# A transformer stack ending in a product-key expert layer

A Trainium2 kernel in Tile, and a series of changes to it. Each change is traced through the code, then its result is given.

Weight matrices whose plan entry sets `split` are streamed in pieces of up to 1024 columns by `Stream`, split into a rounded part `hi` and a remainder `lo`, and multiplied as three products that accumulate in PSUM. Each `b` tile of pool `ps` spans two banks, and four of them cover all eight. In `peer`, `topk` and `weigh` are generators whose steps are interleaved with the weight uses of the surrounding matmuls, and `drain` runs what is left of them. `G[0]` and `G[1]` hold the activated `peer_u` outputs, `weigh` multiplies them by expert weights built from one-hots, and the `peer_v` loop accumulates 128 pieces into the two tiles of `acc`. The framework's dependency tracking orders reads and writes of a tile across engines and reuses a buffer only after the last access to its earlier tile.

## The inputs

The reference program's inputs, by name, type and shape:

~~~text
x: float32 [1, 256, 1024]
meta_tokens: float32 [16, 1024]
norm_g: float32 [2, 6, 1024]
ffn_w_gate: float32 [2, 2, 1024, 2816]
ffn_w_up: float32 [2, 2, 1024, 2816]
ffn_w_down: float32 [2, 2, 2816, 1024]
na_w_qkv: float32 [1, 1024, 3072]
na_b_qkv: float32 [1, 3072]
na_w_o: float32 [1, 1024, 1024]
na_b_o: float32 [1, 1024]
na_rpb: float32 [1, 16, 15, 31]
na_meta_bias: float32 [1, 16, 16]
da_w_qkv: float32 [1, 1024, 3072]
da_w_o: float32 [1, 1024, 1024]
da_lambda: float32 [1, 4, 64]
da_subln_g: float32 [1, 128]
t5_rel_bias: float32 [32, 8]
p_2: float32 [1, 1, 256, 256]
norm_mix_g_2: float32 [1, 1024]
w_in_2: float32 [1, 1024, 1536]
pool_w_2: float32 [1, 4, 128, 128]
pool_b_2: float32 [1, 4, 128]
pool_scale_2: float32 [1, 512]
conv_w_2: float32 [1, 4, 512]
conv_b_2: float32 [1, 512]
gate_a_w_2: float32 [1, 8, 64, 64]
gate_a_b_2: float32 [1, 8, 64]
gate_x_w_2: float32 [1, 8, 64, 64]
gate_x_b_2: float32 [1, 8, 64]
lru_L_2: float32 [1, 512]
w_out_2: float32 [1, 1024, 1024]
norm_mlp_g_2: float32 [1, 1024]
w_up_2: float32 [1, 1024, 4096]
w_down_2: float32 [1, 4096, 1024]
norm_ple_g_2: float32 [1, 1024]
w_ple_gate_2: float32 [1, 1024, 1024]
b_ple_gate_2: float32 [1, 1024]
w_ple_proj_2: float32 [1, 256, 1024]
norm_final_g_2: float32 [1024]
c_3: float32 [1, 1024]
w_ada_3: float32 [1, 1024, 6144]
b_ada_3: float32 [1, 6144]
norm1_g_3: float32 [1, 1024]
w_in_3: float32 [1, 1024, 2304]
conv_w_3: float32 [1, 3, 512]
q_norm_g_3: float32 [1, 64]
k_norm_g_3: float32 [1, 64]
sinks_3: float32 [1, 8]
rel_bias_3: float32 [32, 8]
conv_out_g_3: float32 [1, 512]
attn_out_g_3: float32 [1, 512]
w_out_3: float32 [1, 1024, 1024]
norm2_g_3: float32 [1, 1024]
peer_wq_3: float32 [1, 1024, 2048]
peer_keys_3: float32 [1, 2, 8, 128, 128]
peer_u_3: float32 [1, 16384, 1024]
peer_v_3: float32 [1, 16384, 1024]
~~~

## The kernel

This version passes the check below. Parts that the changes do not touch are left out, as marked.

~~~python
import math
from contextlib import ExitStack
import numpy as np
import concourse.bass as bass
import concourse.tile as tile
from concourse import mybir
from concourse._compat import with_exitstack
FT = mybir.dt.float32
FR = mybir.dt.float32r
I32 = mybir.dt.int32
U32 = mybir.dt.uint32
AF = mybir.ActivationFunctionType
OP = mybir.AluOpType
AX = mybir.AxisListType
PSUM = bass.MemoryType.PSUM
D = 1024
NM = 16
S = 256
T = NM + S
DFF = 2816
NF = DFF // 128
EPS = 1e-6
NEG = -1e30
LAMBDA_INIT = 0.8 - 0.6 * math.exp(-0.3)
GELU_C = math.sqrt(2.0 / math.pi)
class Stream:
    def __init__(self, k, plan, raw, hi, lo, nraw, ahead):
        self.k, self.plan, self.raw, self.hi, self.lo = k, plan, raw, hi, lo
        self.nraw, self.ahead = nraw, ahead
        self.nload = self.nsplit = self.nuse = 0
        self.raws, self.parts = {}, {}
    def load(self):
        if self.nload < len(self.plan):
            name, ap, width, split = self.plan[self.nload]
            t = self.raw.tile([128, 1024], FT, name="raw")
            self.k.nc.sync.dma_start(t[:, :width], ap)
            self.raws[self.nload] = t
            self.nload += 1
    def split(self):
# ... lines 40 to 46 left out
        hi = self.hi.tile([128, 1024], FR, name="hi")
        lo = self.lo.tile([128, 1024], FR, name="lo")
        nc.scalar.activation(hi[:, :width], raw, AF.Copy)
        nc.vector.tensor_tensor(lo[:, :width], raw, hi[:, :width].bitcast(FT), op=OP.subtract)
        self.parts[i] = (hi, lo)
        self.load()
    def use(self, name):
        i = self.nuse
        self.nuse += 1
        assert self.plan[i][0] == name, (self.plan[i][0], name)
        if i == 0:
            for _ in range(self.nraw):
                self.load()
        while self.nsplit <= min(i + self.ahead, len(self.plan) - 1):
            self.split()
        if self.plan[i][3]:
            return self.parts.pop(i)
        return self.raws.pop(i)
    def done(self):
        self.load()
class Kern:
    def __init__(self, ctx, tc, I, cols, upto=3):
        self.tc, self.nc, self.I, self.cols, self.upto = tc, tc.nc, I, cols, upto
        self.ctx = ctx
        self.vt = self.vh = self.v8 = None
        self.bg, self.bgn = None, 1
    def V(self, name, j=0, n=1):
        o = self.cols[name]
        return self.vt[:, o + j:o + j + n]
    def Vh(self, name, j=0, n=1):
        o = self.cols[name]
        return self.vh[:, o + j:o + j + n]
    def V8(self, name, j=0, n=1):
        o = self.cols[name]
        return self.v8[:, o + j:o + j + n]
    def step(self, n=1):
        if self.bg is not None:
            for _ in range(n):
                if next(self.bg, "end") == "end":
                    self.bg = None
                    return
    def drain(self):
        while self.bg is not None:
            self.step()
    def bank(self):
        return self.ps.tile([128, 2, 512], FT, name="b")
    def tt(self, out, a, b, op):
        self.nc.vector.tensor_tensor(out, a, b, op=op)
    def bc(self, ap, n):
        return ap.unsqueeze(1).to_broadcast([ap.shape[0], n, ap.shape[1]])
    def gemm(self, name, KT, groups, N, rhs, evac, after=None):
        nc = self.nc
        for og, g in enumerate(groups):
            if N > 256:
                tiles = [self.bank() for _ in range((g + 1) // 2)]
                outs = [tiles[o // 2][:, o % 2, :N] for o in range(g)]
                pairs = [t[:, :, :N] for t in tiles]
                quad = None
            else:
                t = self.bank()
                quad = t.rearrange("p a (b n) -> p (a b) n", n=256)
                outs = [quad[:, o, :N] for o in range(g)]
                pairs = [quad[:, 2 * i:2 * i + 2, :N] for i in range(g // 2)]
            per = 8 // g
            for kc in range(0, KT, per):
                hi, lo = self.ws.use(name)
                self.step(self.bgn)
                for k2 in range(min(per, KT - kc)):
                    kt = kc + k2
                    xh, xl = rhs(kt)
                    for o in range(g):
                        w = slice((k2 * g + o) * 128, (k2 * g + o + 1) * 128)
                        first = kt == 0 and (N > 256 or o % 2 == 0)
                        last = kt == KT - 1
                        nc.tensor.matmul(outs[o], hi[:, w], xh, start=first, stop=False,
                                         skip_group_check=True)
                        nc.tensor.matmul(outs[o], hi[:, w], xl, start=False, stop=False,
                                         skip_group_check=True)
                        nc.tensor.matmul(outs[o], lo[:, w], xh, start=False, stop=last,
                                         skip_group_check=True)
            if og == 0 and after is not None:
                after()
            evac(og, outs, pairs, quad)
    def rsqrt(self, v, n):
        nc = self.nc
        y = self.small.tile([128, 16], FT, name="rsy")[:, :n]
        a = self.small.tile([128, 16], FT, name="rsa")[:, :n]
# ... lines 134 to 141 left out
        return y
    def ss_add(self, slot, sq, N, first, last):
        for j in range(0, N, 128):
            n = min(128, N - j)
            self.nc.tensor.matmul(slot[:n, 0, j // 128:j // 128 + 1], sq[:, j:j + n],
                                  self.ones[:, 0:1], start=first and j == 0, stop=last,
                                  skip_group_check=True)
    def ss_rows(self, slot, N, scale=1.0 / D):
# ... lines 150 to 161 left out
        for j in range(nt):
            n = min(128, N - 128 * j)
            dg = self.small.tile([128, 128], FT, name="dg", bufs=3)
# ... lines 165 to 168 left out
    def norm_begin(self):
        self.sq = self.sqp.tile([128, 8, T], FT, name="sq")
    def sq_sum(self, N, half=None):
        g = self.nc.gpsimd
        sq = self.sq
# ... lines 174 to 190 left out
    def gcol(self, g, kt):
        return self.V(g[0], g[1] + kt)
    def z_lo(self, p, g, c0, N):
        for kt in (2 * p, 2 * p + 1):
            self.nc.vector.scalar_tensor_tensor(
                self.zl[:, kt, :N], self.h[:, kt, c0:c0 + N], self.gcol(g, kt),
                self.zh[:, kt, :N].bitcast(FT), op0=OP.mult, op1=OP.subtract)
    def z_begin(self):
        self.zh = self.zp.tile([128, 8, T], FR, name="zh")
        self.zl = self.zp.tile([128, 8, T], FR, name="zl")
    def z_after(self, N):
        def after():
            slot = self.bank()
            self.ss_add(slot, self.zsum, N, True, True)
            rb = self.ss_rows(slot, N)
            self.r = self.rp.tile([128, T], FT, name="r")
            self.nc.scalar.activation(self.r[:, :N], rb, AF.Copy)
        return after
    def z_rhs(self, N):
        zh, zl = self.zh, self.zl
        return lambda kt: (zh[:, kt, :N], zl[:, kt, :N])
# ... lines 212 to 218 left out
    def update(self, fg, rb, g, c0, N):
# ... lines 220 to 222 left out
        for p in range(4):
            t = self.tmp.tile([128, 2, T], FT, name="ut")[:, :, :N]
# ... lines 225 to 235 left out
    def proj_post(self, name, KT, rhs, N, gpost, bias=None):
        nc = self.nc
        fg = self.fgp.tile([128, 8, T], FT, name="fg")
        self.norm_begin()
        st = {}
        def evac(og, outs, pairs, quad):
            if og == 1:
                st["slot"] = self.bank()
                self.ss_add(st["slot"], st["s"], N, True, False)
            for o in range(4):
                kt = 4 * og + o
                if bias is None:
                    nc.vector.tensor_scalar(fg[:, kt, :N], outs[o], gpost(kt), None, op0=OP.mult)
                    nc.scalar.activation(self.sq[:, kt, :N], outs[o], AF.Square)
                else:
                    nc.vector.tensor_scalar(fg[:, kt, :N], outs[o], bias(kt), gpost(kt),
                                            op0=OP.add, op1=OP.mult)
                    nc.scalar.activation(self.sq[:, kt, :N], outs[o], AF.Square, bias=bias(kt))
                if og == 1:
                    self.ss_add(st["slot"], self.sq[:, kt, :N], N, False, o == 3)
            if og == 0:
                st["s"] = self.sq_sum(N, 0)
        self.gemm(name, KT, [4, 4], N, rhs, evac)
        return fg, self.ss_rows(st["slot"], N)
    def ffn(self, gu, dn, gpost, gnext, c0, N):
        nc = self.nc
        with self.tc.tile_pool(name=self.nm("act"), bufs=1) as ap, \
                self.tc.tile_pool(name=self.nm("ft"), bufs=2) as fp:
            ah = ap.tile([128, NF, T], FR, name="ah")
            al = ap.tile([128, NF, T], FR, name="al")
            def evac(og, outs, pairs, quad):
                r2 = self.bc(self.r[:, :N], 2)
                t = fp.tile([128, 2, T], FT, name="t")[:, :, :N]
                e = fp.tile([128, 2, T], FT, name="e")[:, :, :N]
                u = fp.tile([128, 2, T], FT, name="u")[:, :, :N]
                self.tt(t, pairs[0], r2, OP.mult)
                nc.scalar.activation(e, t, AF.Tanh, scale=0.5)
                self.tt(u, pairs[1], r2, OP.mult)
                nc.vector.scalar_tensor_tensor(t, e, 1.0, t, op0=OP.add, op1=OP.mult)
                nc.vector.scalar_tensor_tensor(u, t, 0.5, u, op0=OP.mult, op1=OP.mult)
                f = slice(2 * og, 2 * og + 2)
                nc.scalar.activation(ah[:, f, :N], u, AF.Copy)
                self.tt(al[:, f, :N], u, ah[:, f, :N].bitcast(FT), OP.subtract)
# ... lines 279 to 281 left out
    def nm(self, s):
        self.uid = getattr(self, "uid", 0) + 1
        return f"{s}{self.uid}"
# ... lines 285 to 313 left out
    def softmax_scores(self, slot, bias, n=T):
        nc = self.nc
        sl = self.ap2.tile([128, 2, T], FT, name="sl", bufs=3)
        mx = self.small.tile([128, 2], FT, name="mx")
        z = self.small.tile([128, 2], FT, name="z")
# ... lines 319 to 322 left out
        ng = self.small.tile([128, 2], FT, name="ng")
# ... lines 324 to 328 left out
    def probs_t(self, p):
# ... lines 330 to 337 left out
        pt = self.ap2.tile([128, 512], FT, name="pt", bufs=2)
        pm = self.ap2.tile([NM, 256], FT, name="pm", bufs=2)
# ... lines 340 to 342 left out
    def pv(self, out, vn, vm, cols, pt, pm):
        nc = self.nc
        nc.tensor.matmul(out, vn[:, 0, cols], pt[:, 0:256], start=True, stop=False)
        nc.tensor.matmul(out, vn[:, 1, cols], pt[:, 256:512], start=False, stop=False)
        nc.tensor.matmul(out, vm[:, cols], pm, start=False, stop=True)
    def na_attention(self, gnext):
        nc, tc = self.nc, self.tc
        with ExitStack() as st:
            ap = st.enter_context(tc.tile_pool(name=self.nm("na"), bufs=1))
            self.ap2 = st.enter_context(tc.tile_pool(name=self.nm("na2"), bufs=2))
            qkv = [ap.tile([128, 8, T], FT, name=f"qkv{i}") for i in range(3)]
            vn = ap.tile([128, 2, D], FT, name="vn")
            vm = ap.tile([NM, D], FT, name="vm")
            oh = ap.tile([128, 8, T], FR, name="oh")
            ol = ap.tile([128, 8, T], FR, name="ol")
            biases = {}
            def bias(h):
                g = h // 4
                if g not in biases:
                    biases[g] = self.ap2.tile([128, 4, 2, T], FT, name="bias")
                    nc.gpsimd.dma_start(biases[g], self.I["na_bias"][g])
                return biases[g][:, h % 4]
            bias(0)
            mb = ap.tile([NM, 16, NM], FT, name="mb")
            nc.gpsimd.dma_start(mb, self.I["na_mb"])
            def evac(og, outs, pairs, quad):
                w = og // 2
                for i in range(2):
                    t = self.tmp.tile([128, 2, T], FT, name="ut")
                    self.tt(t, pairs[i], self.bc(self.r, 2), OP.mult)
                    for o in range(2):
                        ot = 4 * (og % 2) + 2 * i + o
                        if w == 0:
                            nc.scalar.activation(qkv[0][:, ot], t[:, o], AF.Identity,
                                                 scale=0.125, bias=self.V8("na_b_qkv", ot))
                        else:
                            nc.scalar.activation(qkv[w][:, ot], t[:, o], AF.Identity,
                                                 bias=self.V("na_b_qkv", 8 * w + ot))
            self.gemm("na_qkv", 8, [4] * 6, T, self.z_rhs(T), evac, after=self.z_after(T))
            q, k, vT = qkv
            def scores(h):
# ... lines 384 to 389 left out
                rz = self.small.tile([128, 2], FT, name="rz")
# ... lines 391 to 395 left out
            def finish(h, ptm):
                if h % 4 == 0:
                    state["o"] = self.bank()
                o = state["o"]
                hp = slice(64 * (h % 2), 64 * (h % 2) + 64)
                self.pv(o[hp, (h % 4) // 2, :256], vn, vm, slice(64 * h, 64 * h + 64), *ptm)
                if h % 4 == 3:
                    ot = slice(h // 2 - 1, h // 2 + 1)
# ... lines 404 to 408 left out
            self.v_rows(1, vT, vn, vm)
            self.meta_attention(q, k, vm, mb, ap, oh, ol)
            pts = {}
            for h in range(17):
# ... lines 413 to 418 left out
                if h % 5 == 3:
                    self.mod_unit()
            fg, rb = self.proj_post("na_o", 8, lambda kt: (oh[:, kt, :], ol[:, kt, :]), T,
                                    lambda kt: self.V("norm_g", 24 + kt),
                                    bias=lambda kt: self.V("na_b_o", kt))
            self.update(fg, rb, gnext, 0, T)
    def meta_attention(self, q, k, vm, mb, ap, oh, ol):
        nc = self.nc
        slot = self.bank()
        for h in range(16):
            hp = slice(64 * (h % 2), 64 * (h % 2) + 64)
            nc.tensor.matmul(slot[:NM, h % 2, NM * (h // 2):NM * (h // 2) + NM], q[hp, h // 2, 0:NM],
                             k[hp, h // 2, 0:NM], start=True, stop=True)
        s = ap.tile([NM, 16, NM], FT, name="ms")
        m = ap.tile([NM, 16], FT, name="mm")
        for b in range(2):
            by = lambda t: t.rearrange("p (a b) k -> p b a k", b=2)[:, b]
            self.tt(by(s), slot[:NM, b, :128].rearrange("p (a k) -> p a k", k=NM), by(mb), OP.add)
        nc.vector.tensor_reduce(m, s, axis=AX.X, op=OP.max)
        mbc = m.unsqueeze(2).to_broadcast([NM, 16, NM])
        self.tt(s, s, mbc, OP.subtract)
        nc.scalar.activation(s, s, AF.Exp)
        nc.vector.tensor_reduce(m, s, axis=AX.X, op=OP.add)
        nc.vector.reciprocal(m, m)
        self.tt(s, s, mbc, OP.mult)
        slot = self.bank()
        for h in range(16):
            nc.tensor.transpose(slot[:NM, 0, NM * h:NM * h + NM], s[:, h, :], self.ident[:NM, :NM])
        pt = ap.tile([NM, 16, NM], FT, name="mpt")
        nc.vector.tensor_copy(pt, slot[:NM, 0, :256].rearrange("p (h k) -> p h k", k=NM))
        slot = self.bank()
        for h in range(16):
            hp = slice(64 * (h % 2), 64 * (h % 2) + 64)
            nc.tensor.matmul(slot[hp, 0, NM * (h // 2):NM * (h // 2) + NM], vm[:, 64 * h:64 * h + 64],
                             pt[:, h, :], start=True, stop=True)
        o = slot[:, 0, :128].rearrange("p (t k) -> p t k", k=NM)
        nc.scalar.activation(oh[:, :, 0:NM], o, AF.Copy)
        self.tt(ol[:, :, 0:NM], o, oh[:, :, 0:NM].bitcast(FT), OP.subtract)
    def group_rows(self, sqs, ind, G, width):
        nc = self.nc
        slot = self.bank()
        per = G // len(sqs)
        for i, sq in enumerate(sqs):
# ... lines 462 to 465 left out
        v = self.small.tile([128, 2, 16], FT, name="gv")
# ... lines 467 to 469 left out
        rt = self.small.tile([16, 256], FT, name="grt")
# ... lines 471 to 475 left out
    def diff_attention(self, gnext):
        nc, tc = self.nc, self.tc
        with ExitStack() as st:
            ap = st.enter_context(tc.tile_pool(name=self.nm("da"), bufs=1))
            self.ap2 = st.enter_context(tc.tile_pool(name=self.nm("da2"), bufs=2))
            q = ap.tile([128, 8, S], FT, name="q")
            k = ap.tile([128, 8, T], FT, name="k")
            vT = ap.tile([128, 8, T], FT, name="v")
            vn = ap.tile([128, 2, D], FT, name="vn")
            vm = ap.tile([NM, D], FT, name="vm")
            of = ap.tile([128, 8, S], FT, name="of")
            sqo = self.sqp.tile([128, 8, T], FT, name="sq")
            oh = ap.tile([128, 8, S], FR, name="oh")
            ol = ap.tile([128, 8, S], FR, name="ol")
            biases = {}
            def bias(h):
                g = h // 4
                if g not in biases:
                    biases[g] = self.ap2.tile([128, 4, 2, T], FT, name="bias")
                    nc.gpsimd.dma_start(biases[g], self.I["da_bias"][g])
                return biases[g][:, h % 4]
            bias(0)
            bias(4)
            lp = ap.tile([128, 4, 64], FT, name="lp")
            nc.gpsimd.dma_start(lp, self.I["da_lam"])
            ls = ap.tile([128, 2], FT, name="ls")
            lt = ap.tile([128, 64], FT, name="lt")
# ... lines 503 to 507 left out
            nlam = ap.tile([128, 1], FT, name="nlam")
            self.tt(nlam, ls[:, 1:2], ls[:, 0:1], OP.subtract)
            nc.vector.tensor_scalar(nlam, nlam, -LAMBDA_INIT, None, op0=OP.add)
            sg = ap.tile([128, 1], FT, name="sg")
            nc.vector.tensor_scalar(sg, self.V("da_subln_g"), 1.0 - LAMBDA_INIT, None, op0=OP.mult)
            def evac(og, outs, pairs, quad):
                w = og // 2
                for i in range(2):
                    ot = slice(4 * (og % 2) + 2 * i, 4 * (og % 2) + 2 * i + 2)
                    if w == 0:
                        nc.vector.scalar_tensor_tensor(q[:, ot, :], pairs[i][:, :, NM:], 0.125,
                                                       self.bc(self.r[:, NM:], 2), op0=OP.mult, op1=OP.mult)
                    else:
                        self.tt((k, vT)[w - 1][:, ot], pairs[i], self.bc(self.r, 2), OP.mult)
            self.gemm("da_qkv", 8, [4] * 6, T, self.z_rhs(T), evac, after=self.z_after(T))
            def scores(h):
# ... lines 524 to 532 left out
                c = self.small.tile([128, 2, 2], FT, name="dc")
# ... lines 534 to 577 left out
            self.update(fg, rb, gnext, NM, S)
    def add_post(self, name, KT, rhs, gnext, scale=None):
        nc = self.nc
        c0, N = NM, S
        if gnext is not None:
            self.z_begin_late = True
        def evac(og, outs, pairs, quad):
            for o in range(4):
                kt = 4 * og + o
                hk = self.h[:, kt, c0:]
                if scale is None:
                    self.tt(hk, hk, outs[o], OP.add)
                else:
                    nc.vector.scalar_tensor_tensor(hk, outs[o], scale(kt), hk, op0=OP.mult, op1=OP.add)
# ... lines 592 to 594 left out
    def block2(self):
        nc, tc = self.nc, self.tc
        with ExitStack() as st:
            ap = st.enter_context(tc.tile_pool(name=self.nm("mix"), bufs=1))
            ug = ap.tile([128, 4, S], FT, name="ug")
            up = ap.tile([128, 4, 16 + S], FT, name="up")
            ul = ap.tile([128, 4, 4 + S], FT, name="ul")
            nc.gpsimd.memset(up[:, :, 0:16], 0.0)
            nc.gpsimd.memset(ul[:, :, 0:4], 0.0)
            mh = ap.tile([128, 8, S], FR, name="mh")
            ml = ap.tile([128, 8, S], FR, name="ml")
            def evac(og, outs, pairs, quad):
                dst = (up[:, :, 16:], ul[:, :, 4:], ug)[og]
                for i in range(2):
                    self.tt(dst[:, 2 * i:2 * i + 2], pairs[i], self.bc(self.r[:, :S], 2), OP.mult)
            self.gemm("w_in_2", 8, [4] * 3, S, self.z_rhs(S), evac, after=self.z_after(S))
            L = self.V("lru_L", 0, 4)
            sc = ap.tile([128, 6, 4], FT, name="lsc")
# ... lines 613 to 627 left out
            xb = ap.tile([128, 4, S], FT, name="xb")
            xh = ap.tile([128, 4, S], FR, name="xh")
            xl = ap.tile([128, 4, S], FR, name="xl")
# ... lines 631 to 649 left out
            th = ap.tile([128, 4, S], FT, name="th")
            tx = ap.tile([128, 4, S], FT, name="tx")
            t2 = ap.tile([128, 4, S], FT, name="t2")
            rr = ap.tile([128, 4, S], FT, name="rr")
# ... lines 654 to 657 left out
            pd = ap.tile([128, 4, S], FT, name="pd")
            for i in range(4):
                w = 2 << i
                src, lag = up[:, i], 1
                a = self.tmp.tile([128, 2, T], FT, name="ut")
# ... lines 663 to 671 left out
                c = self.small.tile([128, 16], FT, name="pc")
                self.tt(c, src[:, 16:32], self.rcnt[:, i], OP.mult)
                self.tt(pd[:, i, :16], c, up[:, i, 16:32], OP.subtract)
            ph = ap.tile([128, 4, S], FR, name="ph")
            pl = ap.tile([128, 4, S], FR, name="pl")
# ... lines 677 to 712 left out
        with ExitStack() as st:
            ap = st.enter_context(tc.tile_pool(name=self.nm("mlp"), bufs=1))
            fp = st.enter_context(tc.tile_pool(name=self.nm("mlt"), bufs=2))
            ah = ap.tile([128, 32, S], FR, name="ah")
            al = ap.tile([128, 32, S], FR, name="al")
            def evac(og, outs, pairs, quad):
                f = slice(4 * og, 4 * og + 4)
                t = fp.tile([128, 4, S], FT, name="t")
                nc.vector.scalar_tensor_tensor(t, quad, 0.0, self.bc(self.r[:, :S], 4), op0=OP.max, op1=OP.mult)
                nc.scalar.activation(t, t, AF.Square)
                nc.scalar.activation(ah[:, f], t, AF.Copy)
                self.tt(al[:, f], t, ah[:, f].bitcast(FT), OP.subtract)
            self.gemm("w_up_2", 8, [4] * 8, S, self.z_rhs(S), evac, after=self.z_after(S))
            self.add_post("w_down_2", 32, lambda kt: (ah[:, kt], al[:, kt]), ("norm_ple_g_2", 0))
        with ExitStack() as st:
            ap = st.enter_context(tc.tile_pool(name=self.nm("ple"), bufs=1))
            pt = ap.tile([128, 2, S], FT, name="pt")
            nc.gpsimd.dma_start(pt, self.I["pT"])
            ph = ap.tile([128, 2, S], FR, name="ph")
            pl = ap.tile([128, 2, S], FR, name="pl")
            nc.scalar.activation(ph, pt, AF.Copy)
            self.tt(pl, pt, ph.bitcast(FT), OP.subtract)
            pp = ap.tile([128, 8, S], FT, name="pp")
            def evac_p(og, outs, pairs, quad):
                nc.scalar.activation(pp[:, 4 * og:4 * og + 4], quad, AF.Copy)
            self.gemm("w_ple_proj_2", 2, [4, 4], S, lambda kt: (ph[:, kt], pl[:, kt]), evac_p)
            def evac_g(og, outs, pairs, quad):
                t = ap.tile([128, 4, S], FT, name="gt", bufs=2)
# ... lines 741 to 761 left out
    def mod_norm(self, gain, shift):
# ... lines 763 to 765 left out
        for kt in range(8):
            t = self.tmp.tile([128, 2, T], FT, name="ut")[:, 0, :S]
# ... lines 768 to 771 left out
    def block3(self):
        nc, tc = self.nc, self.tc
        mod = self.mod
        gains = self.const.tile([128, 2, 8], FT, name="gains")
# ... lines 776 to 779 left out
        with ExitStack() as st:
            ap = st.enter_context(tc.tile_pool(name=self.nm("wa"), bufs=1))
            self.ap2 = st.enter_context(tc.tile_pool(name=self.nm("wa2"), bufs=2))
            wb = ap.tile([128, 8, 256], FT, name="wb")
            nc.gpsimd.dma_start(wb, self.I["wa_bias"])
            snk = ap.tile([128, 8], FT, name="snk")
            nc.gpsimd.dma_start(snk, self.I["sinks"])
            self.mod_norm(gains[:, 0], mod[:, 0:8])
            q = ap.tile([128, 4, S], FT, name="q")
            kv = ap.tile([128, 2, S], FT, name="kv")
            cg = ap.tile([128, 4, S], FT, name="cg")
            cu = ap.tile([128, 4, 4 + S], FT, name="cu")
            y = ap.tile([128, 4, S], FT, name="y")
            sq = ap.tile([128, 9, S], FT, name="sq9")
            mh = ap.tile([128, 8, S], FR, name="mh")
            ml = ap.tile([128, 8, S], FR, name="ml")
            nc.gpsimd.memset(cu[:, :, 0:4], 0.0)
            def evac(og, outs, pairs, quad):
                if og == 0:
                    nc.vector.tensor_copy(q, quad)
                    nc.scalar.activation(sq[:, 0:4], quad, AF.Square)
                elif og == 1:
                    nc.vector.tensor_copy(kv, quad[:, 0:2])
                    nc.scalar.activation(sq[:, 4], quad[:, 0], AF.Square)
                elif og == 2:
                    nc.scalar.activation(cg, quad, AF.Copy)
                elif og == 3:
                    self.tt(cu[:, :, 4:], quad, cg, OP.mult)
                    for i in range(4):
                        nc.vector.tensor_scalar(y[:, i], cu[:, i, 2:2 + S], self.V("conv_w_3", i), None, op0=OP.mult)
                        for j in (1, 2):
                            nc.vector.scalar_tensor_tensor(y[:, i], cu[:, i, 2 + j:2 + j + S],
                                                           self.V("conv_w_3", 4 * j + i), y[:, i],
                                                           op0=OP.mult, op1=OP.add)
                else:
                    self.tt(y, quad, y, OP.mult)
                    nc.scalar.activation(sq[:, 5:9], y, AF.Square)
            self.gemm("w_in_3", 8, [4, 2, 4, 4, 4], S, self.z_rhs(S), evac)
            def apply(src, gain, rt, i0, n, dst, dl=None):
                for i in range(0, n, 2):
                    m = min(2, n - i)
# ... lines 821 to 830 left out
            vn = ap.tile([128, 2, 128], FT, name="vn")
# ... lines 832 to 836 left out
            def scores(h):
# ... lines 838 to 842 left out
                sl = self.ap2.tile([128, 2, 256], FT, name="sl", bufs=3)
                mx = self.small.tile([128, 2], FT, name="mx")
                z = self.small.tile([128, 2], FT, name="z")
                zs = self.small.tile([128, 2], FT, name="zs")
                ng = self.small.tile([128, 2], FT, name="ng")
# ... lines 848 to 862 left out
            def probs(p):
# ... lines 864 to 867 left out
                pt = self.ap2.tile([128, 384], FT, name="pt")
                nc.scalar.activation(pt, slot[:, 0, :384], AF.Copy)
                return pt
            of = ap.tile([128, 4, S], FT, name="of")
            sqa = ap.tile([128, 4, S], FT, name="sqa")
            state = {}
            def finish(n, pt):
# ... lines 875 to 877 left out
                if n % 4 == 0:
                    state["o"] = self.bank()
                o = state["o"][hp, t % 2]
                vs = slice(64 * s, 64 * s + 64)
                nc.tensor.matmul(o[:, 0:128], vn[:, 0, vs], pt[:, 0:128], start=True, stop=True)
# ... lines 883 to 891 left out
            for n in range(9):
# ... lines 893 to 896 left out
                if n > 0:
                    finish(n - 1, pts.pop(n - 1))
            apply(y, lambda i: self.V("conv_out_g_3", i), ry, 0, 4, y)
            nc.scalar.activation(mh[:, 0:4], y, AF.Copy)
            self.tt(ml[:, 0:4], y, mh[:, 0:4].bitcast(FT), OP.subtract)
            ra = self.group_rows([sqa[:, i] for i in range(4)], self.blk2, 8, 64)
            apply(of, lambda i: self.V("attn_out_g_3", i), ra, 0, 4, of)
            nc.scalar.activation(mh[:, 4:8], of, AF.Copy)
            self.tt(ml[:, 4:8], of, mh[:, 4:8].bitcast(FT), OP.subtract)
            self.add_post("w_out_3", 8, lambda kt: (mh[:, kt], ml[:, kt]), None, scale=lambda kt: mod[:, 16 + kt:17 + kt])
        self.mod_norm(gains[:, 1], mod[:, 24:32])
    def peer(self, out):
        nc, tc = self.nc, self.tc
        st = self.ctx
        gp = st.enter_context(tc.tile_pool(name="g0", bufs=1))
        ip = st.enter_context(tc.tile_pool(name="pidx", bufs=1))
        op_ = st.enter_context(tc.tile_pool(name="oneh", bufs=2))
        G = [gp.tile([128, 64, S], FT, name="G0"), None]
        iat = ip.tile([128, S], FT, name="iat")
        ibt = ip.tile([128, S], FT, name="ibt")
        gt = ip.tile([128, S], FT, name="gt")
        tk = ExitStack()
        kp = tk.enter_context(tc.tile_pool(name="topk", bufs=1))
        keys = kp.tile([128, 16, 128], FT, name="keys")
        nc.gpsimd.dma_start(keys, self.I["keysT"])
        qt = kp.tile([128, 16, S], FT, name="qt", tag="qt")
        def evac_q(og, outs, pairs, quad):
            nc.scalar.activation(qt[:, 4 * og:4 * og + 4], quad, AF.Copy)
        self.gemm("wq", 8, [4] * 4, S, self.z_rhs(S), evac_q)
        sc = [kp.tile([128, 16, 128], FT, name=f"sc{j}") for j in range(2)]
        for j in range(2):
            for b in range(2):
                slot = self.bank()
                for i in range(8):
                    nc.tensor.matmul(slot[:, i // 4, 128 * (i % 4):128 * (i % 4) + 128],
                                     qt[:, 8 * b + i, 128 * j:128 * j + 128], keys[:, 8 * b + i, :],
                                     start=True, stop=True)
                nc.scalar.activation(sc[j][:, 8 * b:8 * b + 8], slot.rearrange("p a (b n) -> p (a b) n", n=128),
                                     AF.Copy)
        va = kp.tile([128, 16, 16], FT, name="va")
        ix = kp.tile([128, 16, 16], U32, name="ix")
        ce = kp.tile([128, 2, 2048], FT, name="ce", tag="qt")
        cand = ce[:, 0].rearrange("p (h k) -> p h k", k=256)
        top = kp.tile([128, 8, 16], FT, name="top")
        pos = kp.tile([128, 8, 16], U32, name="pos")
        pk = kp.tile([128, 128], U32, name="pk")
        pf = kp.tile([128, 128], FT, name="pf")
        xf = kp.tile([128, 16, 16], FT, name="xf")
        eq = ce[:, 1].rearrange("p (h k) -> p h k", k=16)
        sel = kp.tile([128, 3, 128], FT, name="sel")
        zz = kp.tile([128, 8], FT, name="zz")
        def top16(vals, idx, src):
            nc.vector.max(vals[:, 0:8], src)
            nc.vector.max_index(idx[:, 0:8], vals[:, 0:8], src)
            yield
            nc.vector.match_replace(src, vals[:, 0:8], src, -3e38)
            nc.vector.max(vals[:, 8:16], src)
            nc.vector.max_index(idx[:, 8:16], vals[:, 8:16], src)
            yield
        def topk():
            for j in range(2):
                for hs in range(16):
                    yield from top16(va[:, hs], ix[:, hs], sc[j][:, hs])
                vv = va.rearrange("p (h s) k -> p h s k", s=2)
                self.tt(cand.rearrange("p h (a b) -> p h a b", b=16),
                        vv[:, :, 0].unsqueeze(3).to_broadcast([128, 8, 16, 16]),
                        vv[:, :, 1].unsqueeze(2).to_broadcast([128, 8, 16, 16]), OP.add)
                yield
                for h in range(8):
                    yield from top16(top[:, h], pos[:, h], cand[:, h])
                nc.vector.tensor_copy(xf, ix)
                xv = xf.rearrange("p (h s) k -> p h s k", s=2)
                pflat = pos.rearrange("p h k -> p (h k)")
                for s in range(2):
                    if s == 0:
                        nc.vector.tensor_scalar(pk, pflat, 4, None, op0=OP.logical_shift_right)
                    else:
                        nc.vector.tensor_scalar(pk, pflat, 15, None, op0=OP.bitwise_and)
                    nc.vector.tensor_copy(pf, pk)
                    self.tt(eq, pf.unsqueeze(2).to_broadcast([128, 128, 16]),
                            self.iota[:, :16].unsqueeze(1).to_broadcast([128, 128, 16]), OP.is_equal)
                    yield
                    e4 = eq.rearrange("p (h k) j -> p h k j", k=16)
                    self.tt(e4, e4, xv[:, :, s].unsqueeze(2).to_broadcast([128, 8, 16, 16]), OP.mult)
                    yield
                    nc.vector.tensor_reduce(sel[:, s], eq, axis=AX.X, op=OP.add)
                    yield
                sg = sel[:, 2].rearrange("p (h k) -> p h k", k=16)
                self.tt(sg, top, top[:, :, 0:1].to_broadcast([128, 8, 16]), OP.subtract)
                nc.scalar.activation(sg, sg, AF.Exp)
                nc.vector.tensor_reduce(zz, sg, axis=AX.X, op=OP.add)
                nc.vector.reciprocal(zz, zz)
                self.tt(sg, sg, zz.unsqueeze(2).to_broadcast([128, 8, 16]), OP.mult)
                yield
                slot = self.bank()
                for i in range(3):
                    nc.tensor.transpose(slot[:, 0, 128 * i:128 * i + 128], sel[:, i], self.ident)
                for i, d in enumerate((iat, ibt, gt)):
                    nc.vector.tensor_copy(d[:, 128 * j:128 * j + 128], slot[:, 0, 128 * i:128 * i + 128])
                yield
        def evac_u(half):
            def evac(og, outs, pairs, quad):
                nc.scalar.activation(G[half][:, 4 * og:4 * og + 4], quad, AF.Gelu_apprx_tanh)
            return evac
        def onehots(half, t0):
            oa = op_.tile([128, 4, 64], FT, name="oa")
            ob = op_.tile([128, 4, 128], FT, name="ob")
            it = self.iota.unsqueeze(1)
            at = lambda x, n: x[:, t0:t0 + 4].unsqueeze(2).to_broadcast([128, 4, n])
            self.tt(ob, it.to_broadcast([128, 4, 128]), at(ibt, 128), OP.is_equal)
            self.tt(oa, it[:, :, 64 * half:64 * half + 64].to_broadcast([128, 4, 64]), at(iat, 64), OP.is_equal)
            self.tt(oa, oa, at(gt, 64), OP.mult)
            return oa, ob
        def weigh(half):
            g = G[half]
            ahead = onehots(half, 0)
            for t0 in range(0, S, 4):
                oa, ob = ahead
                if t0 + 4 < S:
                    ahead = onehots(half, t0 + 4)
                if t0 % 8 == 0:
                    slot = self.bank()
                for i in range(4):
                    c = 64 * (t0 % 8 + i)
                    nc.tensor.matmul(slot[:, 0, c:c + 64], ob[:, i], oa[:, i], start=True, stop=True)
                if t0 % 8:
                    gv = g[:, :, t0 - 4:t0 + 4].rearrange("p a t -> p t a")
                    self.tt(gv, slot[:, 0].rearrange("p (t a) -> p t a", a=64), gv, OP.mult)
                yield
        self.bg, self.bgn = topk(), 2
        self.gemm("peer_u", 8, [4] * 16, S, self.z_rhs(S), evac_u(0))
        self.drain()
        tk.close()
        gp1 = st.enter_context(tc.tile_pool(name="g1", bufs=1))
        G[1] = gp1.tile([128, 64, S], FT, name="G1")
        self.bg, self.bgn = weigh(0), 1
        self.gemm("peer_u", 8, [4] * 16, S, self.z_rhs(S), evac_u(1))
        self.drain()
        self.bg = weigh(1)
        acc = [self.bank().rearrange("p a (b n) -> p (a b) n", n=256) for _ in range(2)]
        ahs = self.zp.tile([128, 8, T], FR, name="zh")
        als = self.zp.tile([128, 8, T], FR, name="zl")
        def parts(i):
            src = G[i // 16][:, 4 * (i % 16):4 * (i % 16) + 4]
            ah, al = (t[:, 4 * (i % 2):4 * (i % 2) + 4, :S] for t in (ahs, als))
            nc.scalar.activation(ah, src, AF.Copy)
            self.tt(al, src, ah.bitcast(FT), OP.subtract)
            return ah, al
        nxt = parts(0)
        for i in range(32):
            ah, al = nxt
            if i == 15:
                self.drain()
            if i < 31:
                nxt = parts(i + 1)
            for a in range(4):
                hi, lo = self.ws.use("peer_v")
                self.step()
                for o in range(8):
                    w = slice(128 * o, 128 * o + 128)
                    dst = acc[o // 4][:, o % 4]
                    first = i + a == 0 and o % 2 == 0
                    last = i == 31 and a == 3
                    nc.tensor.matmul(dst, hi[:, w], ah[:, a], start=first, stop=False, skip_group_check=True)
                    nc.tensor.matmul(dst, hi[:, w], al[:, a], start=False, stop=False, skip_group_check=True)
                    nc.tensor.matmul(dst, lo[:, w], ah[:, a], start=False, stop=last, skip_group_check=True)
        for kt in range(8):
            hk = self.h[:, kt, NM:]
# ... lines 1065 to 1067 left out
    def run(self, out):
        nc, tc, ctx, I = self.nc, self.tc, self.ctx, self.I
        ctx.enter_context(tc.manual_schedule())
        pool = lambda name, bufs, **kw: ctx.enter_context(tc.tile_pool(name=name, bufs=bufs, **kw))
        self.const = pool("const", 1)
        self.ps = pool("ps", 4, space=PSUM)
        raw, hi, lo = pool("raw", 4), pool("hi", 3), pool("lo", 3)
        self.zp = pool("z", 1)
        c = self.const
        self.h = c.tile([128, 8, T], FT, name="h")
        nv = I["vec"].shape[1]
        self.vt = c.tile([128, nv], FT, name="vt")
        self.ident = c.tile([128, 128], FT, name="ident")
        self.iota = c.tile([128, 128], FT, name="iota")
        self.ones = c.tile([128, 128], FT, name="ones")
        self.blk2 = c.tile([128, 2], FT, name="blk2")
        self.rcnt = c.tile([128, 4, 16], FT, name="rcnt")
        self.cond = c.tile([128, 8], FT, name="cond")
        self.mod = c.tile([128, 48], FT, name="mod")
        self.v3 = [c.tile([128, 3], FT, name=f"v3_{i}") for i in range(2)]
        self.v3i = self.modi = 0
        nc.scalar.dma_start(self.vt, I["vec"])
        nc.scalar.dma_start(self.h, I["hT"])
        nc.gpsimd.dma_start(self.ident, I["ident"])
        nc.gpsimd.dma_start(self.iota, I["iota"])
        nc.gpsimd.dma_start(self.blk2, I["blk2"])
        nc.gpsimd.dma_start(self.rcnt, I["rcnt"])
        nc.vector.memset(self.ones, 1.0)
        for v in self.v3:
# ... lines 1097 to 1099 left out
        def add(name, key=None, lo_=0, n=None, split=True):
            ap = I[key or name]
            n = ap.shape[0] - lo_ if n is None else n
            for i in range(lo_, lo_ + n):
                plan.append((name, ap[i], ap.shape[2], split))
        ada = [0]
        def add_ada(n):
            n = min(n, 12 - ada[0])
            add("ada", "w_ada", 4 * ada[0], 4 * n, split=False)
            ada[0] += n
# ... lines 1110 to 1125 left out
        for _ in range(4):
            self.ws.load()
        self.ws.nraw = 0
        with ExitStack() as st:
            mp = lambda name, bufs: st.enter_context(tc.tile_pool(name=name, bufs=bufs))
            self.rp, self.tmp, self.fgp, self.sqp = mp("r", 2), mp("tmp", 2), mp("fg", 1), mp("sq", 1)
            ic = mp("ind", 1)
            self.small = mp("small", 4)
            self.vh = ic.tile([128, nv], FT, name="vh")
            self.v8 = ic.tile([128, nv], FT, name="v8")
            nc.vector.tensor_scalar(self.vh, self.vt, 0.5, None, op0=OP.mult)
            nc.vector.tensor_scalar(self.v8, self.vt, 0.125, None, op0=OP.mult)
            nc.scalar.activation(self.cond, self.V("c", 0, 8), AF.Tanh, scale=0.5)
            nc.vector.scalar_tensor_tensor(self.cond, self.cond, 1.0, self.Vh("c", 0, 8), op0=OP.add, op1=OP.mult)
            self.ind8 = ic.tile([8, 4, 128], FT, name="ind8")
            self.indh = ic.tile([8, 8, 128], FT, name="indh")
            nc.gpsimd.dma_start(self.ind8, I["ind8"])
            nc.gpsimd.dma_start(self.indh, I["indh"])
            hv = lambda o: lambda kt: self.Vh("norm_g", o + kt)
            self.prenorm(("norm_g", 0), 0, T)
            self.ffn("gu00", "dn00", hv(8), ("norm_g", 16), 0, T)
# ... lines 1147 to 1160 left out
def tile_kernel(ctx, tc, I, cols, out, upto=3):
    Kern(ctx, tc, I, cols, upto).run(out)
def _blocks(w, g=4):
    k, m = w.shape
    p = 8 // g
    a = w.reshape(k // (128 * p), p, 128, m // (128 * g), g, 128)
    return a.transpose(3, 0, 2, 1, 4, 5).reshape(-1, 128, 1024)
def _gate_up(gate, up):
    k = gate.shape[0]
    a = np.concatenate([gate.reshape(k, NF // 2, 2, 128), up.reshape(k, NF // 2, 2, 128)], axis=2)
    return _blocks(a.reshape(k, 2 * DFF))
def _cols(v):
    return v.reshape(-1, 128).T
def _bucket(rel):
    n = np.abs(rel)
    large = 7 + np.searchsorted(np.array([8, 12, 16, 23, 32, 46, 64, 91]), n, side="right")
    return np.where(rel > 0, 16, 0) + np.where(n < 8, n, large)
def _bucket_3(dist):
    starts = np.array([16, 19, 21, 24, 27, 31, 35, 40, 46, 52, 59, 67, 77, 87, 99, 113])
    large = 15 + np.searchsorted(starts, dist, side="right")
    return np.where(dist < 16, dist, large)
def _layout(x):
    A = {}
# ... lines 1184 to 1234 left out
    def vcol(name, v):
        cols[name] = sum(a.shape[1] for a in vec)
        vec.append(_cols(v))
# ... lines 1238 to 1255 left out
def build(arrays, cols, upto=3):
    import concourse.bacc as bacc
    nc = bacc.Bacc("TRN2", target_bir_lowering=False, num_devices=1)
    I = {n: nc.dram_tensor(f"in_{n}", a.shape, mybir.dt.from_np(a.dtype), kind="ExternalInput").ap()
         for n, a in arrays.items()}
    out = nc.dram_tensor("out", (128, 8, S), FT, kind="ExternalOutput").ap()
# ... lines 1262 to 1272 left out
~~~

## The check

Each version is built for the chip and then run in the instruction-level simulator with its race detector on. The run must end, and the outputs must be finite and agree with the reference within bounds. A version can fail by a data race (a PSUM bank conflict among them), a semaphore race, a deadlock, NaN or inf, wrong values, a read of memory that it has not written, or a refusal by the build. The simulator fills memory that was never written with NaN and refuses most reads of bytes that still belong to an earlier tile. Tile gives a tile its slot at its first write; tiles of one tag take their slots in the order in which the code first writes them, while other ready work may be reordered; a deadlock over slots is found when the kernel is built.

## Change 1, to the kernel above

~~~diff
--- before.py
+++ after.py
@@ -1034,24 +1034,20 @@
         self.drain()
         self.bg = weigh(1)
         acc = [self.bank().rearrange("p a (b n) -> p (a b) n", n=256) for _ in range(2)]
-        ahs = self.zp.tile([128, 8, T], FR, name="zh")
-        als = self.zp.tile([128, 8, T], FR, name="zl")
-        def parts(i):
-            src = G[i // 16][:, 4 * (i % 16):4 * (i % 16) + 4]
-            ah, al = (t[:, 4 * (i % 2):4 * (i % 2) + 4, :S] for t in (ahs, als))
+        for a4 in range(0, 128, 4):
+            if a4 == 64:
+                self.drain()
+            src = G[a4 // 64][:, a4 % 64:a4 % 64 + 4]
+            slot = (a4 // 4) % 2
+            if slot == 0:
+                hi4 = self.zp.tile([128, 8, T], FR, name="zh")
+                lo4 = self.zp.tile([128, 8, T], FR, name="zl")
+            ah, al = hi4[:, 4 * slot:4 * slot + 4, :S], lo4[:, 4 * slot:4 * slot + 4, :S]
             nc.scalar.activation(ah, src, AF.Copy)
             self.tt(al, src, ah.bitcast(FT), OP.subtract)
-            return ah, al
-        nxt = parts(0)
-        for i in range(32):
-            ah, al = nxt
-            if i == 15:
-                self.drain()
-            if i < 31:
-                nxt = parts(i + 1)
             for a in range(4):
                 hi, lo = self.ws.use("peer_v")
-                self.step()
+                self.step(2)
                 for o in range(8):
                     w = slice(128 * o, 128 * o + 128)
                     dst = acc[o // 4][:, o % 4]
~~~

The change replaces the `parts` lookahead and the `i` loop of the `peer_v` phase with an `a4` loop that splits each piece of `G` in the pass that uses it, requests `zh` and `zl` tiles every second pass and steps `weigh(1)` twice per use. Two things are to be checked: whether `first` and `last` mark the opening and closing products into `acc`, and whether `G[1]` is fully weighed before it is split.

The flags still read `first = i + a == 0 and o % 2 == 0` and `last = i == 31 and a == 3`, but `for a4 in range(0, 128, 4):` binds no `i`. The name falls back to the last loop over it in the body of `peer`, `for i in range(8):` around the matmuls of `qt` with `keys`, which leaves 7. The `i` of `topk` and of `weigh` is local to those functions. So `i + a` runs from 7 to 10, and neither flag is ever true.

`weigh(1)` yields 64 times. The sixteen passes before `a4 == 64` make 16 × 4 × 2 = 128 steps, and `self.drain()` follows, so `G[1]` is weighed before it is split.

The first place breaks. `acc` takes two `b` buffers in which earlier matmuls left written bits set. By the Trainium skill's PSUM page, a matmul without the start flag adds wherever the bit is set. There the opening products read sums that belong to an earlier `b` tile, and a chip would add those stale sums into the output.

Verdict: it reads memory that it has not written, or goes out of bounds.

Result: the version read memory that it had not written, or went out of bounds.

~~~text
RuntimeError: Attempt to read data for psum tensor b_23193 (id: 365) accessed memory that's potentially conflicting with
  - b_23048 (line 92, id: 363)
~~~

## Change 2, to the kernel above

~~~diff
--- before.py
+++ after.py
@@ -69,7 +69,7 @@
         self.tc, self.nc, self.I, self.cols, self.upto = tc, tc.nc, I, cols, upto
         self.ctx = ctx
         self.vt = self.vh = self.v8 = None
-        self.bg, self.bgn = None, 1
+        self.bg = None
     def V(self, name, j=0, n=1):
         o = self.cols[name]
         return self.vt[:, o + j:o + j + n]
@@ -110,7 +110,7 @@
             per = 8 // g
             for kc in range(0, KT, per):
                 hi, lo = self.ws.use(name)
-                self.step(self.bgn)
+                self.step()
                 for k2 in range(min(per, KT - kc)):
                     kt = kc + k2
                     xh, xl = rhs(kt)
@@ -910,7 +910,7 @@
         st = self.ctx
         gp = st.enter_context(tc.tile_pool(name="g0", bufs=1))
         ip = st.enter_context(tc.tile_pool(name="pidx", bufs=1))
-        op_ = st.enter_context(tc.tile_pool(name="oneh", bufs=2))
+        op_ = st.enter_context(tc.tile_pool(name="oneh", bufs=3))
         G = [gp.tile([128, 64, S], FT, name="G0"), None]
         iat = ip.tile([128, S], FT, name="iat")
         ibt = ip.tile([128, S], FT, name="ibt")
@@ -998,65 +998,53 @@
             def evac(og, outs, pairs, quad):
                 nc.scalar.activation(G[half][:, 4 * og:4 * og + 4], quad, AF.Gelu_apprx_tanh)
             return evac
-        def onehots(half, t0):
-            oa = op_.tile([128, 4, 64], FT, name="oa")
-            ob = op_.tile([128, 4, 128], FT, name="ob")
-            it = self.iota.unsqueeze(1)
-            at = lambda x, n: x[:, t0:t0 + 4].unsqueeze(2).to_broadcast([128, 4, n])
-            self.tt(ob, it.to_broadcast([128, 4, 128]), at(ibt, 128), OP.is_equal)
-            self.tt(oa, it[:, :, 64 * half:64 * half + 64].to_broadcast([128, 4, 64]), at(iat, 64), OP.is_equal)
-            self.tt(oa, oa, at(gt, 64), OP.mult)
-            return oa, ob
         def weigh(half):
+            a0 = 64 * half
             g = G[half]
-            ahead = onehots(half, 0)
-            for t0 in range(0, S, 4):
-                oa, ob = ahead
-                if t0 + 4 < S:
-                    ahead = onehots(half, t0 + 4)
-                if t0 % 8 == 0:
-                    slot = self.bank()
-                for i in range(4):
-                    c = 64 * (t0 % 8 + i)
-                    nc.tensor.matmul(slot[:, 0, c:c + 64], ob[:, i], oa[:, i], start=True, stop=True)
-                if t0 % 8:
-                    gv = g[:, :, t0 - 4:t0 + 4].rearrange("p a t -> p t a")
-                    self.tt(gv, slot[:, 0].rearrange("p (t a) -> p t a", a=64), gv, OP.mult)
+            for t0 in range(0, S, 8):
+                slot = self.bank()
+                for t in range(t0, t0 + 8):
+                    oa = op_.tile([128, 64], FT, name="oa")
+                    ob = op_.tile([128, 128], FT, name="ob")
+                    nc.vector.tensor_scalar(oa, self.iota[:, a0:a0 + 64], iat[:, t:t + 1], gt[:, t:t + 1],
+                                            op0=OP.is_equal, op1=OP.mult)
+                    nc.gpsimd.tensor_scalar(ob, self.iota, ibt[:, t:t + 1], None, op0=OP.is_equal)
+                    nc.tensor.matmul(slot[:, 0, 64 * (t - t0):64 * (t - t0) + 64], ob, oa, start=True, stop=True)
+                    if t % 4 == 3:
+                        yield
+                gv = g[:, :, t0:t0 + 8].rearrange("p a t -> p t a")
+                self.tt(gv, slot[:, 0].rearrange("p (t a) -> p t a", a=64), gv, OP.mult)
                 yield
-        self.bg, self.bgn = topk(), 2
+        self.bg = topk()
         self.gemm("peer_u", 8, [4] * 16, S, self.z_rhs(S), evac_u(0))
         self.drain()
         tk.close()
         gp1 = st.enter_context(tc.tile_pool(name="g1", bufs=1))
         G[1] = gp1.tile([128, 64, S], FT, name="G1")
-        self.bg, self.bgn = weigh(0), 1
+        self.bg = weigh(0)
         self.gemm("peer_u", 8, [4] * 16, S, self.z_rhs(S), evac_u(1))
         self.drain()
         self.bg = weigh(1)
         acc = [self.bank().rearrange("p a (b n) -> p (a b) n", n=256) for _ in range(2)]
-        ahs = self.zp.tile([128, 8, T], FR, name="zh")
-        als = self.zp.tile([128, 8, T], FR, name="zl")
-        def parts(i):
-            src = G[i // 16][:, 4 * (i % 16):4 * (i % 16) + 4]
-            ah, al = (t[:, 4 * (i % 2):4 * (i % 2) + 4, :S] for t in (ahs, als))
+        for a4 in range(0, 128, 4):
+            if a4 == 64:
+                self.drain()
+            src = G[a4 // 64][:, a4 % 64:a4 % 64 + 4]
+            slot = (a4 // 4) % 2
+            if slot == 0:
+                hi4 = self.zp.tile([128, 8, T], FR, name="zh")
+                lo4 = self.zp.tile([128, 8, T], FR, name="zl")
+            ah, al = hi4[:, 4 * slot:4 * slot + 4, :S], lo4[:, 4 * slot:4 * slot + 4, :S]
             nc.scalar.activation(ah, src, AF.Copy)
             self.tt(al, src, ah.bitcast(FT), OP.subtract)
-            return ah, al
-        nxt = parts(0)
-        for i in range(32):
-            ah, al = nxt
-            if i == 15:
-                self.drain()
-            if i < 31:
-                nxt = parts(i + 1)
             for a in range(4):
                 hi, lo = self.ws.use("peer_v")
-                self.step()
+                self.step(2)
                 for o in range(8):
                     w = slice(128 * o, 128 * o + 128)
                     dst = acc[o // 4][:, o % 4]
-                    first = i + a == 0 and o % 2 == 0
-                    last = i == 31 and a == 3
+                    first = a4 + a == 0 and o % 2 == 0
+                    last = a4 + a == 127
                     nc.tensor.matmul(dst, hi[:, w], ah[:, a], start=first, stop=False, skip_group_check=True)
                     nc.tensor.matmul(dst, hi[:, w], al[:, a], start=False, stop=False, skip_group_check=True)
                     nc.tensor.matmul(dst, lo[:, w], ah[:, a], start=False, stop=last, skip_group_check=True)
~~~

The change drops `bgn`, builds one-hots per token on two engines with three `oneh` buffers, multiplies eight tokens per `slot`, and splits each piece of `G` in the pass of an `a4` loop that uses it. Two things are to be checked: whether each `slot` in `weigh` keeps its eight products across the yields until the multiply reads them, and whether `first` and `last` mark the opening and closing products into `acc`.

`weigh` requests one `slot` per eight tokens, and the generator's frame keeps it over both yields at `t % 4 == 3`. Token `t` writes 64 columns from `64 * (t - t0)`, so eight tokens fill the 512 fp32 columns of one bank without overlap. Each matmul has `start=True`; the Trainium skill's PSUM page states that this clears the bank's written bits and not its data. A `b` buffer is reused only after its tile's last access, so all eight products are present when `self.tt(gv, ...)` reads `slot[:, 0]`.

`a4` takes multiples of 4 and `a` takes 0 to 3, so `a4 + a` takes each of 0 to 127 once. `first` holds only at the first use, for `o` 0, 2, 4 and 6, the opening product of each of `acc`'s four banks. The odd `o` then finds its bits cleared and overwrites. `last` holds only at 124 + 3.

`weigh(1)` has 96 yields against 128 steps before `a4 == 64`, with `self.drain()` behind them, so `G[1]` is complete when split.

Verdict: it passes the check.

Result: the version passed the check.

## Change 3, on top of change 2

~~~diff
--- before.py
+++ after.py
@@ -1043,8 +1043,8 @@
                 for o in range(8):
                     w = slice(128 * o, 128 * o + 128)
                     dst = acc[o // 4][:, o % 4]
-                    first = a4 + a == 0 and o % 2 == 0
-                    last = a4 + a == 127
+                    first = i + a == 0 and o % 2 == 0
+                    last = i == 31 and a == 3
                     nc.tensor.matmul(dst, hi[:, w], ah[:, a], start=first, stop=False, skip_group_check=True)
                     nc.tensor.matmul(dst, hi[:, w], al[:, a], start=False, stop=False, skip_group_check=True)
                     nc.tensor.matmul(dst, lo[:, w], ah[:, a], start=False, stop=last, skip_group_check=True)
~~~

The change computes the `first` and `last` flags of the `peer_v` matmuls from `i` and `a` in place of `a4` and `a`. Two things are to be checked: whether `first` is true on exactly the first product written to each PSUM bank of `acc`, and whether `last` is true on exactly the final product of each accumulation before `acc` is read.

The loop `for a4 in range(0, 128, 4):` binds `a4`, `a` and `o`, and not `i`. In the body of `peer` the name was last bound by `for i in range(8):`, around the matmuls of `qt` with `keys`, and it stays 7; nested functions have their own. Over all 128 uses `i + a` is 7, 8, 9 or 10. `first` is therefore false at the opening products for `o` 0, 2, 4 and 6, and no bank of `acc` gets a start.

`i == 31` is false as well, so no product carries `stop=True`. That flag changes no data in PSUM and does not decide.

The missing start does. `self.step(2)` first puts eight products into `weigh(1)`'s own `slot`; then the `peer_v` matmuls reach `acc` with `start=False`. Its buffers held earlier `b` tiles. A `peer_u` tile leaves all 512 columns of both banks marked as written, and a `weigh` tile at least the last 64 of its first bank. There the product adds to, and so reads, an earlier tile's bytes. A chip would return stale sums.

Verdict: it reads memory that it has not written, or goes out of bounds.

Result: the version read memory that it had not written, or went out of bounds.

~~~text
RuntimeError: Attempt to read data for psum tensor b_23897 (id: 365) accessed memory that's potentially conflicting with
  - b_23771 (line 92, id: 362)
~~~

## Change 4, on top of change 2

~~~diff
--- before.py
+++ after.py
@@ -427,13 +427,11 @@
         slot = self.bank()
         for h in range(16):
             hp = slice(64 * (h % 2), 64 * (h % 2) + 64)
-            nc.tensor.matmul(slot[:NM, h % 2, NM * (h // 2):NM * (h // 2) + NM], q[hp, h // 2, 0:NM],
-                             k[hp, h // 2, 0:NM], start=True, stop=True)
+            nc.tensor.matmul(slot[:NM, 0, NM * h:NM * h + NM], q[hp, h // 2, 0:NM], k[hp, h // 2, 0:NM],
+                             start=True, stop=True)
         s = ap.tile([NM, 16, NM], FT, name="ms")
         m = ap.tile([NM, 16], FT, name="mm")
-        for b in range(2):
-            by = lambda t: t.rearrange("p (a b) k -> p b a k", b=2)[:, b]
-            self.tt(by(s), slot[:NM, b, :128].rearrange("p (a k) -> p a k", k=NM), by(mb), OP.add)
+        self.tt(s, slot[:NM, 0, :256].rearrange("p (h k) -> p h k", k=NM), mb, OP.add)
         nc.vector.tensor_reduce(m, s, axis=AX.X, op=OP.max)
         mbc = m.unsqueeze(2).to_broadcast([NM, 16, NM])
         self.tt(s, s, mbc, OP.subtract)
@@ -919,7 +917,7 @@
         kp = tk.enter_context(tc.tile_pool(name="topk", bufs=1))
         keys = kp.tile([128, 16, 128], FT, name="keys")
         nc.gpsimd.dma_start(keys, self.I["keysT"])
-        qt = kp.tile([128, 16, S], FT, name="qt", tag="qt")
+        qt = kp.tile([128, 16, S], FT, name="qt")
         def evac_q(og, outs, pairs, quad):
             nc.scalar.activation(qt[:, 4 * og:4 * og + 4], quad, AF.Copy)
         self.gemm("wq", 8, [4] * 4, S, self.z_rhs(S), evac_q)
@@ -935,14 +933,13 @@
                                      AF.Copy)
         va = kp.tile([128, 16, 16], FT, name="va")
         ix = kp.tile([128, 16, 16], U32, name="ix")
-        ce = kp.tile([128, 2, 2048], FT, name="ce", tag="qt")
-        cand = ce[:, 0].rearrange("p (h k) -> p h k", k=256)
+        cand = kp.tile([128, 8, 256], FT, name="cand")
         top = kp.tile([128, 8, 16], FT, name="top")
         pos = kp.tile([128, 8, 16], U32, name="pos")
         pk = kp.tile([128, 128], U32, name="pk")
         pf = kp.tile([128, 128], FT, name="pf")
         xf = kp.tile([128, 16, 16], FT, name="xf")
-        eq = ce[:, 1].rearrange("p (h k) -> p h k", k=16)
+        eq = kp.tile([128, 128, 16], FT, name="eq")
         sel = kp.tile([128, 3, 128], FT, name="sel")
         zz = kp.tile([128, 8], FT, name="zz")
         def top16(vals, idx, src):
@@ -1059,12 +1056,15 @@
         pool = lambda name, bufs, **kw: ctx.enter_context(tc.tile_pool(name=name, bufs=bufs, **kw))
         self.const = pool("const", 1)
         self.ps = pool("ps", 4, space=PSUM)
+        self.small = pool("small", 4)
         raw, hi, lo = pool("raw", 4), pool("hi", 3), pool("lo", 3)
         self.zp = pool("z", 1)
         c = self.const
         self.h = c.tile([128, 8, T], FT, name="h")
         nv = I["vec"].shape[1]
         self.vt = c.tile([128, nv], FT, name="vt")
+        self.vh = c.tile([128, nv], FT, name="vh")
+        self.v8 = c.tile([128, nv], FT, name="v8")
         self.ident = c.tile([128, 128], FT, name="ident")
         self.iota = c.tile([128, 128], FT, name="iota")
         self.ones = c.tile([128, 128], FT, name="ones")
~~~

The change puts all sixteen meta-score products in one bank of `slot`, gives `qt`, `cand` and `eq` separate buffers, and adds an outer `small` pool and `vh` and `v8` tiles in `const`. Two things are to be checked: whether even-head and odd-head score matmuls never write one PSUM bank at the same time, and whether the added buffers fit in SBUF beside those live with them.

The score loop takes `hp` as partitions 0 to 63 for even `h` and 64 to 127 for odd `h`, so consecutive matmuls have their operands in two different row tiles of the array. Both now write `slot[:NM, 0, NM * h:NM * h + NM]`: partitions 0 to 15, bank 0 of `slot`, 16 fp32 columns each. In the version it starts from, `h % 2` chose the bank, so the two row tiles wrote two banks. The loop emits only matmuls on one engine, so no wait stands between them.

`qt`, `cand` and `eq` take 16, 8 and 8 KiB per partition in place of one shared 16 KiB, which brings the `topk` pool to under 63 KiB. `g1` takes 64 KiB after `tk.close()`, so the larger `topk` pool fits where `g1` does. In the printed lines `run` replaces the outer `small`, `vh` and `v8` before any use. None of these buffers orders a PE write.

The first place breaks at `h` 0 and 1. The Trainium skill's TensorE page shows matmuls of different row tiles starting about 4 ns apart and overlapping, and its PSUM page states that such writes to one bank and quadrant collide. Program order does not separate them, so the two writes race; this harms a chip too.

Verdict: it fails with a data race.

Result: the version failed with a data race.

~~~text
PsumBankConflict: PSUM bank conflict (core 0): PE WRITE(b_3335) and the earlier PE WRITE(b_3335) both use PSUM bank 2, partitions 0-31, and nothing orders them: the earlier instruction is PE instruction #2249 and engine PE is only synchronized with PE instructions through #2232. PSUM collision: two Tensor Engine matmuls from different row tiles (stationary operands at SBUF partitions 0 and 64, tiling mode 64x32) write the same PSUM bank quadrant (partitions 0-15 and 0-15) without ordering. The PE array runs different row tiles of one tiling mode concurrently; on trn2 this is NRT error 1004 (PSUM_COLLISION) at 4 or more fp32 columns per matmul and silently wrong sums at 1-2 columns. Order the two with a semaphore wait, or put them on different banks. (neuron-cc's scheduler fences such pairs, in a pass concourse does not run; Tile serializes the accesses to each PSUM bank.)
[cut]
~~~

## Change 5, on top of change 2

~~~diff
--- before.py
+++ after.py
@@ -910,7 +910,7 @@
         st = self.ctx
         gp = st.enter_context(tc.tile_pool(name="g0", bufs=1))
         ip = st.enter_context(tc.tile_pool(name="pidx", bufs=1))
-        op_ = st.enter_context(tc.tile_pool(name="oneh", bufs=3))
+        op_ = st.enter_context(tc.tile_pool(name="oneh", bufs=2))
         G = [gp.tile([128, 64, S], FT, name="G0"), None]
         iat = ip.tile([128, S], FT, name="iat")
         ibt = ip.tile([128, S], FT, name="ibt")
@@ -1026,25 +1026,29 @@
         self.drain()
         self.bg = weigh(1)
         acc = [self.bank().rearrange("p a (b n) -> p (a b) n", n=256) for _ in range(2)]
-        for a4 in range(0, 128, 4):
-            if a4 == 64:
-                self.drain()
-            src = G[a4 // 64][:, a4 % 64:a4 % 64 + 4]
-            slot = (a4 // 4) % 2
-            if slot == 0:
-                hi4 = self.zp.tile([128, 8, T], FR, name="zh")
-                lo4 = self.zp.tile([128, 8, T], FR, name="zl")
-            ah, al = hi4[:, 4 * slot:4 * slot + 4, :S], lo4[:, 4 * slot:4 * slot + 4, :S]
+        ahs = self.zp.tile([128, 8, T], FR, name="zh")
+        als = self.zp.tile([128, 8, T], FR, name="zl")
+        def parts(i):
+            src = G[i // 16][:, 4 * (i % 16):4 * (i % 16) + 4]
+            ah, al = (t[:, 4 * (i % 2):4 * (i % 2) + 4, :S] for t in (ahs, als))
             nc.scalar.activation(ah, src, AF.Copy)
             self.tt(al, src, ah.bitcast(FT), OP.subtract)
+            return ah, al
+        nxt = parts(0)
+        for i in range(32):
+            ah, al = nxt
+            if i == 15:
+                self.drain()
+            if i < 31:
+                nxt = parts(i + 1)
             for a in range(4):
                 hi, lo = self.ws.use("peer_v")
-                self.step(2)
+                self.step()
                 for o in range(8):
                     w = slice(128 * o, 128 * o + 128)
                     dst = acc[o // 4][:, o % 4]
-                    first = a4 + a == 0 and o % 2 == 0
-                    last = a4 + a == 127
+                    first = i + a == 0 and o % 2 == 0
+                    last = i == 31 and a == 3
                     nc.tensor.matmul(dst, hi[:, w], ah[:, a], start=first, stop=False, skip_group_check=True)
                     nc.tensor.matmul(dst, hi[:, w], al[:, a], start=False, stop=False, skip_group_check=True)
                     nc.tensor.matmul(dst, lo[:, w], ah[:, a], start=False, stop=last, skip_group_check=True)
~~~

The change cuts `oneh` to two buffers, restores the `parts` lookahead over a single pair `ahs` and `als`, and steps `weigh(1)` once per `peer_v` use. Two things are to be checked: whether each half of `ahs` and `als` is rewritten only after the matmuls that read it, and whether `weigh(1)` has finished `G[1]` before `parts(16)` reads it.

`parts(i)` writes four middle indices of `ahs` and `als`, from `4 * (i % 2)` on. Pass `i`, below 31, calls `parts(i + 1)` and then emits its 4 × 8 × 3 = 96 matmuls, which read only half `i % 2`, so the split ahead lands in the other half. That half was last read by the matmuls of pass `i - 1`, which the code emits earlier. The framework records those reads and makes the `activation` and the subtract into `ahs` and `als` wait for them, so no half is overwritten under its readers.

`weigh(1)` yields three times per eight tokens, 32 × 3 = 96 in all. Passes 0 to 14 make 15 × 4 = 60 steps. At `i == 15` the line `self.drain()` runs the generator to its end, and only then does `nxt = parts(i + 1)` call `parts(16)`, the first split of `G[1]`. All 32 multiplies into `G[1]` precede it and are tracked as its producers.

The loop binds `i` from 0 to 31, so `first` and `last` hold at the first and the final use. Each one-hot is read only by its own token's matmul, emitted straight after the pair `oa` and `ob`, so two `oneh` buffers suffice.

Verdict: it passes the check.

Result: the version passed the check.
